# Layer-norm rstd spread across partitions: from fp32 identity matmuls to split fp32r diagonals built on GpSimd, with rescaled variance and new ordering

A Trainium2 kernel in raw Bass, reviewed for correctness before it was run.

## The reference

~~~python
import jax, jax.numpy as jnp
from jax import lax
import numpy as np
D_MODEL = 1024
BATCH = 1
SEQ = 4096
DEPTH = 1
DEC_BATCH = 1
DEC_SEQ = 32
PAST_LEN = 4096
CHUNK = 64
D_MIX = D_MODEL
D_A = D_MIX // 2
D_B = D_MIX - D_A
CONV_A = 3
CONV_B = 31
RMS_EPS = 1e-6
LN_EPS = 1e-5
D_IN = 4 * D_A + 3 * D_B
SPLITS = [D_A, 2 * D_A, 3 * D_A, 4 * D_A, 4 * D_A + D_B, 4 * D_A + 2 * D_B]
kernel_name = "hybrid_shortconv_conformerconv_stream_step"
def rms_norm(x, g):
    x32 = x.astype(jnp.float32)
    y = x32 * lax.rsqrt(jnp.mean(x32 * x32, axis=-1, keepdims=True) + RMS_EPS)
    return (y * g.astype(jnp.float32)).astype(x.dtype)
def layer_norm(x, g, b):
    x32 = x.astype(jnp.float32)
    mu = jnp.mean(x32, axis=-1, keepdims=True)
    xc = x32 - mu
    var = jnp.mean(xc * xc, axis=-1, keepdims=True)
    y = xc * lax.rsqrt(var + LN_EPS) * g.astype(jnp.float32) + b.astype(jnp.float32)
    return y.astype(x.dtype)
def causal_dwconv(hist, u, w):
    k1 = w.shape[0] - 1
    xp = jnp.concatenate([hist.astype(u.dtype), u], axis=1)
    y = lax.conv_general_dilated(
        xp, w[:, None, :].astype(u.dtype), window_strides=(1,), padding='VALID',
        dimension_numbers=('NWC', 'WIO', 'NWC'), feature_group_count=u.shape[-1])
    return y, xp[:, xp.shape[1] - k1:, :]
def mixer_layer(x, hist_a, hist_b, norm_g, w_in, conv_a_w, conv_b_w, conv_b_bias,
                ln_b_g, ln_b_b, w_out):
    hn = rms_norm(x, norm_g)
    proj = jnp.einsum('btd,de->bte', hn, w_in.astype(hn.dtype))
    h_a, b_a, c_a, z_a, a_b, g_b, z_b = jnp.split(proj, SPLITS, axis=-1)
    conv_a, new_a = causal_dwconv(hist_a, c_a * h_a, conv_a_w)
    out_a = b_a * conv_a * jax.nn.silu(z_a)
    v_b = a_b * jax.nn.sigmoid(g_b)
    conv_b, new_b = causal_dwconv(hist_b, v_b, conv_b_w)
    s_b = jax.nn.silu(layer_norm(conv_b + conv_b_bias.astype(conv_b.dtype), ln_b_g, ln_b_b))
    out_b = s_b * jax.nn.silu(z_b)
    mixed = jnp.concatenate([out_a, out_b], axis=-1)
    y = jnp.einsum('bte,ed->btd', mixed, w_out.astype(mixed.dtype))
    return x + y, new_a, new_b
def setup_inputs(seed: int = 0) -> dict:
    key = jax.random.key(seed)
    ks = jax.random.split(key, 14)
    f32 = jnp.float32
    return {
        "x_prompt": jax.random.normal(ks[0], (BATCH, SEQ, D_MODEL), f32),
        "x_sample": jax.random.normal(ks[1], (DEC_BATCH, DEC_SEQ, D_MODEL), f32),
        "state_conv_a": jax.random.normal(ks[2], (DEPTH, DEC_BATCH, CONV_A - 1, D_A), f32),
        "state_conv_b": 0.5 * jax.random.normal(ks[3], (DEPTH, DEC_BATCH, CONV_B - 1, D_B), f32),
        "norm_g": 1.0 + 0.02 * jax.random.normal(ks[4], (DEPTH, D_MODEL), f32),
        "w_in": jax.random.normal(ks[5], (DEPTH, D_MODEL, D_IN), f32) * D_MODEL ** -0.5,
        "conv_a_w": jax.random.normal(ks[6], (DEPTH, CONV_A, D_A), f32) * CONV_A ** -0.5,
        "conv_b_w": jax.random.normal(ks[7], (DEPTH, CONV_B, D_B), f32) * CONV_B ** -0.5,
        "conv_b_bias": 0.02 * jax.random.normal(ks[8], (DEPTH, D_B), f32),
        "ln_b_g": 1.0 + 0.02 * jax.random.normal(ks[9], (DEPTH, D_B), f32),
        "ln_b_b": 0.02 * jax.random.normal(ks[10], (DEPTH, D_B), f32),
        "w_out": jax.random.normal(ks[11], (DEPTH, D_MIX, D_MODEL), f32) * D_MIX ** -0.5,
        "final_norm_g": 1.0 + 0.02 * jax.random.normal(ks[12], (D_MODEL,), f32),
    }
def reference(x_prompt, x_sample, state_conv_a, state_conv_b, norm_g, w_in, conv_a_w,
              conv_b_w, conv_b_bias, ln_b_g, ln_b_b, w_out, final_norm_g):
    hp, hs = x_prompt, x_sample
    bp = x_prompt.shape[0]
    pa_list, pb_list, sa_list, sb_list = [], [], [], []
    for l in range(DEPTH):
        zero_a = jnp.zeros((bp, CONV_A - 1, D_A), hp.dtype)
        zero_b = jnp.zeros((bp, CONV_B - 1, D_B), hp.dtype)
        hp, pa, pb = mixer_layer(hp, zero_a, zero_b, norm_g[l], w_in[l], conv_a_w[l],
                                 conv_b_w[l], conv_b_bias[l], ln_b_g[l], ln_b_b[l], w_out[l])
        hs, sa, sb = mixer_layer(hs, state_conv_a[l], state_conv_b[l], norm_g[l], w_in[l],
                                 conv_a_w[l], conv_b_w[l], conv_b_bias[l], ln_b_g[l],
                                 ln_b_b[l], w_out[l])
        pa_list.append(pa); pb_list.append(pb); sa_list.append(sa); sb_list.append(sb)
    y_prompt = rms_norm(hp, final_norm_g)
    y_sample = rms_norm(hs, final_norm_g)
    new_conv_a_prompt = jnp.stack(pa_list, axis=0)
    new_conv_b_prompt = jnp.stack(pb_list, axis=0)
    new_conv_a_sample = jnp.stack(sa_list, axis=0)
    new_conv_b_sample = jnp.stack(sb_list, axis=0)
    return (y_prompt, y_sample, new_conv_a_prompt, new_conv_b_prompt, new_conv_a_sample, new_conv_b_sample)
_drawn_inputs = setup_inputs
def setup_inputs(seed=0):
    import zlib
    import numpy as np
    out = dict(_drawn_inputs(seed))
    spreads = {}
    factors = {'conv_b_bias': 6.37, 'ln_b_g': 8.0, 'ln_b_b': 8.0, 'final_norm_g': 2.888}
    for name, (base, spread) in spreads.items():
        noise = np.random.default_rng([zlib.crc32(name.encode()), seed]).standard_normal(out[name].shape)
        drawn = base * np.exp(spread * noise) if base else spread * noise
        out[name] = __import__('jax').numpy.asarray(drawn.astype(out[name].dtype))
    for name, factor in factors.items():
        out[name] = (out[name] * factor).astype(out[name].dtype)
    return out
~~~

## The kernel before

This version passed the check below.

Parts that the change does not touch are left out, as marked.

~~~python
import concourse.bass as bass
from concourse import mybir
from contextlib import ExitStack
F32 = mybir.dt.float32
F32R = mybir.dt.float32r
I32 = mybir.dt.int32
ALU = mybir.AluOpType
ACT = mybir.ActivationFunctionType
P = 128
D = 1024
KC = D // P
DA = 512
JT = DA // P
SEQ, SAMPLE = 4096, 32
KA, KB = 3, 31
HA, HB = KA - 1, KB - 1
RMS_EPS, LN_EPS = 1e-6, 1e-5
RMS_SCALE = D ** -0.5
BLOCKS = 9
TB = 460
PAD = BLOCKS * TB - SEQ - SAMPLE
S0, P0 = PAD, PAD + SAMPLE
TOK = BLOCKS * TB
RSTD_MOVES = 6
STAT_COLS = 4
STAT_ROWS = TB // STAT_COLS
HALF = KC // 2
HC = HALF * P
SECTION = {"h": 0, "b": 1, "c": 2, "z": 3, "a": 4, "g": 5, "zb": 6}
ORDER = [("ga", 0), ("zz", 0), ("hc", 0), ("ga", 1), ("bz", 0), ("hc", 1), ("bz", 1),
# ... lines 31 to 33 left out
UNITS = 5
PERIODS = UNITS * G14
II, III = G14, 4 * G14
PRODUCTS = 7 * (III - II)
# ... lines 38 to 45 left out
FIRST_TILES = [(n, t) for b in range(2) for n in range(2) for t in (2 * b, 2 * b + 1)]
TILE_AT = {nt: c + 1 for c, nt in enumerate(FIRST_TILES + [(n, t) for n in range(2, G14) for t in range(4)])}
# ... lines 48 to 53 left out
CHUNK_OF = [0, 4, 5, 1, 6, 7, 3]
P1, P5, P6, P2, P7, P3, P4 = range(7)
QA, QB, QD, QC = 0, 1, 2, 3
QUARTER = {"A": QA, "B": QB, "D": QD, "C": QC}
TILE_QUARTER = "ADBC"
# ... lines 59 to 90 left out
ACT_AT, DVE_AT, POOL_AT = numbered(act_ops), numbered(dve_ops), numbered(pool_ops)
FIRST_SCALED = [(0, "A"), (1, "A"), (1, "D"), (0, "B"), (1, "B"), (1, "C")]
SCALED_AT = {x: c + 1 for c, x in enumerate(FIRST_SCALED + [(n, q) for n in range(2, II) for q in scaled_ops(n)])}
# ... lines 94 to 102 left out
JOBS = UNITS * JT
ACC_W = [SAMPLE + HB + 2 * TB - P0, 2 * TB, 2 * TB, 2 * TB, TB]
CA_W = [SAMPLE + HA + 2 * TB - P0, 2 * TB, 2 * TB, 2 * TB, TB]
VW, UW = 968, 928
VP, UP = HB + SAMPLE + HB, HA + SAMPLE + HA
# ... lines 108 to 139 left out
TAPS_BEFORE, TAPS_AFTER, JOB_END, TAPS_LEFT = tap_plan()
def conv_sent(job):
    return 32 * (job + 1) if job < JT else 32 * JT + 16 * (job + 1 - JT)
OB = 512
RT = OB // P
OBLOCKS = SEQ // OB
PAIRS = SEQ // (2 * P)
ACC_BANK, STAT_BANK, SQUARE_BANK = 6, 7, 6
HI_ORDER = [0, 1, 3, 2, 4, 5, 6]
RING = [4, 5, 6, 7, 0, 1]
DEEP = len(RING)
RAW_E, RAW_F, STAGE = 2, 3, 8
RSTD_SLOT = 8
FIRST_BANKS, SUM_BANKS = [7, 5], [6, 5]
OUT_FORMS = [P1, P2, P3, P5, P7, P6, P4]
FORM_STEPS = JT * len(OUT_FORMS)
FORM_PERIODS = len(OUT_FORMS) + 1
FORM_START = II + 5
OUT_ADDS = {P1: (0, 0), P5: (1, 1), P6: (0, 1), P2: (0, 0), P7: (1, 1), P3: (0, 1), P4: (1, 0)}
FORM_PLACES = 8
LAST_BANKS = [(3, 4), (5, 7)]
# ... lines 161 to 165 left out
def build_program(nc, A):
    ctx = ExitStack()
    with ctx:
        def sb(name, shape, dt=F32, scope=ctx):
            return scope.enter_context(nc.sbuf_tensor(name, shape, dt))
        def sb_two(name, shape, scope=ctx):
            with ExitStack() as short:
                split = sb(name, shape, F32R, short)
            return split, sb(f"{name}_f32", shape, F32, scope)
        def sem(name):
            return ctx.enter_context(nc.semaphore(name))
        conv_d = nc.dram_tensor("conv_spill", [DA, TOK], F32).ap()
        zb_d = nc.dram_tensor("zb_spill", [DA, TOK], F32).ap()
        outa_d = nc.dram_tensor("outa_spill", [DA, TOK], F32).ap()
        rstd_d = nc.dram_tensor("rstd_spill", [1, BLOCKS * P * STAT_COLS], F32).ap()
        forms_d = nc.dram_tensor("weight_forms", [G14, P, 8 * 2 * HC], F32).ap()
        out_forms_d = nc.dram_tensor("out_weight_forms", [7, P, JT * 2 * DA], F32).ap()
# ... lines 183 to 185 left out
        wb = sb("conv_b_taps", [P, JT, KB])
        bias_b = sb("conv_b_bias_sb", [P, JT])
        wa = sb("conv_a_taps", [P, JT, KA])
        hist_b = sb("hist_b", [P, JT, HB])
        hist_a = sb("hist_a", [P, JT, HA])
        v_carry = sb("v_carry", [P, JT, HB])
        u_carry = sb("u_carry", [P, JT, HA])
        ln_g = sb("ln_g", [P, JT])
        ln_b = sb("ln_b", [P, JT])
        minus_half = sb("minus_half", [P, 1])
        eps = sb("rms_eps", [P, 1])
        ones = sb("ones", [P, 1])
        ln_eps = sb("ln_eps", [P, 1])
        var_cols = sb("ln_var_columns", [P, RT])
        rstd_cols = sb("ln_rstd_columns", [P, RT])
        x_sq_sum = sb("x_mean_square", [P, 2 * STAT_COLS])
        x_var = sb("x_mean_square_eps", [P, 2 * STAT_COLS])
        x_rs = sb("x_rstd_columns", [P, 2 * STAT_COLS])
        ssq = sb("half_row_mean_sq", [P, 4])
        mean_sq = sb("row_mean_sq_eps", [P, 4])
        rstd = sb("rstd", [P, 2])
        with ExitStack() as short:
            first_squares_0 = sb("first_squares", [P, KC, TB], F32, short)
        early = ExitStack()
        v = sb("v", [P, 2, VW], F32, early)
        acc = sb("conv_b_out", [P, 944], F32, early)
        sets = sb("sets", [P, 2, 4, TB], F32, early)
        ca = sb("conv_a_acc", [P, 2 * TB], F32, early)
        u = sb("u", [P, UW], F32, early)
        row = sb("x_row", [P, D], F32, early)
        spread = sb("rstd_spread", [P, TB + 4], F32, early)
# ... lines 217 to 244 left out
        FORMS = [ring[:, x, :, :] for x in early_places] + [fx0, fx1, ring[:, last_place, :, :]]
        FORMS_F32 = [ring_f32[:, x, :, :] for x in early_places] + [fx0_f32, fx1_f32, ring_f32[:, last_place, :, :]]
        ps = ctx.enter_context(nc.psum_tensor("ps", [P, 8, 512], F32))
# ... lines 248 to 265 left out
        def first_pair(n):
            return sets[:, n % 2, QA:QA + 2, :].rearrange("p b t -> p (b t)")
        def chunks(g, a, b, f32=False):
            if g % 2:
                return (ring_f32 if f32 else ring)[:, a:b, :, :]
# ... lines 271 to 391 left out
        fg_in = sem("final_gain_in")
        cb_in = [sem(f"conv_b_in_{s}") for s in range(2)]
        zb_in = sem("silu_zb_in")
        oa_first_in = sem("first_out_a_in")
        oa_in = sem("out_a_in")
        ln_sum = sem("ln_sums")
        ln_sum_hi = sem("ln_sum_hi")
        ln_sum_lo = sem("ln_sum_lo")
        ln = sem("ln_steps")
        ln_mean = sem("ln_mean")
        ln_sq = sem("ln_squares")
        ln_var = sem("ln_var")
        ln_cols_sum = sem("ln_columns_summed")
        ln_cols_var = sem("ln_columns_var")
        ln_cols_rstd = sem("ln_columns_rstd")
        ln_silu = sem("ln_silu")
        sums_made = sem("out_in_form_sums")
        form_hi = sem("out_in_form_hi")
        raw_lo = sem("out_in_raw_lo")
        sum_lo = sem("out_in_sum_lo")
        out_done = sem("out_products")
        x_rows_in = [sem(f"x_rows_in_{s}") for s in range(2)]
        h_add = sem("h_added")
        h_sq = sem("h_halves_squared")
        h_part = sem("h_mean_square_parts")
        h_rstd = sem("h_rstd")
        y_done = sem("y_done")
        sample_hi = sem("sample_rows_hi")
        sample_lo = sem("sample_rows_lo")
        last_half = sem("last_rows_half_multiplied")
        last_cross = sem("last_rows_times_low_weights")
# ... lines 423 to 516 left out
        def ln_cols(L):
            return S0 if L == OBLOCKS else P0 + L * OB
        def ln_width(L):
            return P if L == OBLOCKS else OB
        def is_last(L):
            return L == OBLOCKS
        def ln_event(L, step):
            at = {"centre": 1, "squares": 3, "normalised": 4}
            if L == 0:
                return at.get(step, 6)
            return 6 + 5 * (L - 1) + at.get(step, 5)
        def col_tiles(L):
            return 1 if is_last(L) else RT
        def cb_arrived(L):
# ... lines 531 to 545 left out
        def form_at(m, i):
            return 7 * m + i
        def form_part(m, i, part, f32=False):
            place = (FORMS_F32 if f32 else FORMS)[form_at(m, i) % FORM_PLACES]
            return place[:, part, :].rearrange("p (e t) -> p e t", e=JT)
# ... lines 551 to 574 left out
        FIRST_LN_SLOT = {"sums": 1, "sum_high": 3, "sum_low": 3, "mean": 4, "squares": 5, "square_sums": 6, "columns": 8,
                         "spread": 10, "silus": 11, "gate": 12}
        LN_SLOT = {"sums": -2, "sum_high": -2, "sum_low": -2, "mean": 1, "squares": 2, "square_sums": 3, "columns": 5,
# ... lines 578 to 586 left out
        def _(sp):
# ... lines 588 to 611 left out
            def send_rstd(w, b):
# ... lines 613 to 615 left out
                first = (BLK0 + TB * (2 * w + b - 1) - stat_at(2 * w + b)) // STAT_COLS
                sp.dma_start(dst, x_rs[first:first + STAT_ROWS, STAT_COLS * b:STAT_COLS * (b + 1)]).then_inc(rstd_out, 16)
            def spread_rstd(w, b):
                sp.wait_ge(rstd_out, 16 * stat_count(w, b))
                need(sp, x_scaled, 8 * (stat_count(w, b) - 1))
                at = P * STAT_COLS * (2 * w + b)
                sp.dma_start(spread[:, 0:TB], rstd_d[:, at:at + TB].to_broadcast([P, TB])).then_inc(x_spread, 16)
            def prepare_x(n, early):
                w, g = unit(n) + 1, x_step(n)
# ... lines 625 to 645 left out
            def store_weights(g):
                dst = forms_d[g].rearrange("p (c l m) -> p c l m", c=8, l=2)
                sp.wait_ge(w_lo_w, 2 * g + 2)
                for a, b in ((0, 2), (3, 4)):
                    sp.dma_start(dst[:, a:b], chunks(g, a, b).bitcast(F32)).then_inc(forms_out[0][g % 2], 16)
            def store_sums(g):
                dst = forms_d[g].rearrange("p (c l m) -> p c l m", c=8, l=2)
                sp.wait_ge(w_lo_s, 2 * g + 2)
                sp.dma_start(dst[:, 4:8], chunks(g, 4, 8).bitcast(F32)).then_inc(forms_out[1][g % 2], 16)
            def load_ring(g, c, slot):
                src = forms_d[g].rearrange("p (c l m) -> p c l m", c=8, l=2)
# ... lines 657 to 684 left out
            def store_out_form(e, j):
                sp.wait_ge(wr_lo, form_done(e, j))
                dst = out_forms_d[OUT_FORMS[j]].rearrange("p (e l m) -> p e l m", e=JT, l=2)[:, e]
                sp.dma_start(dst, ring[:, STAGE, :, :].bitcast(F32)).then_inc(wr_out, 16)
            def make_out_forms(n):
                if form_step(n - 1):
# ... lines 691 to 728 left out
            def store_conv(job):
# ... lines 730 to 732 left out
                if uu == 0:
                    sp.dma_start(dst[:, S0:P0], acc[:, 0:SAMPLE]).then_inc(conv_out, 16)
                    sp.dma_start(dst[:, P0:2 * TB], acc[:, SAMPLE + HB:ACC_W[0]]).then_inc(conv_out, 16)
                else:
                    at = 2 * TB * uu
                    sp.dma_start(dst[:, at:at + ACC_W[uu]], acc[:, 0:ACC_W[uu]]).then_inc(conv_out, 16)
            def store_convs(n):
                for job in range(JOBS):
# ... lines 741 to 744 left out
            def first_loads(g, c):
                if g in (2, 3) and c in (0, 2):
                    j = 2 * (g % 2) + c // 2
                    if j == 0:
                        sp.wait_ge(wr_out, 16 * FORM_STEPS)
                        sp.wait_ge(conv_out, conv_sent(7))
                    sp.dma_start(cb0[:, j, :], conv_d[P * j:P * (j + 1), ln_cols(0):ln_cols(0) + OB]).then_inc(cb_in[0], 16)
                if g == 11 and c == 1:
                    load_cb(1)
                if g == 13 and c == 1:
                    sp.wait_ge(zb_in, 32)
                    load_zb(1)
                if g == 11 and c in (0, 2):
                    if c == 0:
                        for s in range(2):
                            sp.wait_ge(spill_ab[s], ab_sent(2 * G14 + s))
                            sp.wait_ge(spill_dc[s], dc_sent(2 * G14 + s))
                        sp.wait_ge(ln, ln_event(0, "squares"))
                    else:
                        sp.wait_ge(ln_cols_sum, 1)
                    sp.dma_start(ta if c == 0 else tb[:, :, :], columns_of(zb_d, 0, OB)[:, c:c + 2]).then_inc(zb_in, 16)
                if g == 12 and c == 3:
                    sp.wait_ge(half_done, 51)
                    sp.dma_start(oa_first, columns_of(outa_d, 0, 2 * P)).then_inc(oa_first_in, 16)
                if g == 13 and c == 0:
                    sp.wait_ge(dve_made, DVE_AT[period_of("bz", 4, JT - 1), "z"])
                    sp.wait_ge(u_state, 16 * 8)
                    load_x_rows(0)
            def rows_of(R, name):
                return A[f"{name}_prompt"][P * R:P * (R + 1), :]
            def load_x_rows(m):
                if m >= 2:
                    sp.wait_ge(y_out[m % 2], 32 * (m // 2))
# ... lines 778 to 791 left out
            def load_zb(L):
                if L >= 2:
                    sp.wait_ge(ln, ln_event(L - 1, "gated"))
                w = ln_width(L)
                sp.dma_start(zb[:, :, 0:w], columns_of(zb_d, L, w)).then_inc(zb_in, 16)
# ... lines 797 to 892 left out
            load_x_rows(1)
            sp.dma_start(fgain[:, :], A["final_norm_g"].to_broadcast([P, D])).then_inc(fg_in, 16)
            for m in range(PAIRS):
                L = m // 2
# ... lines 897 to 906 left out
                    if t == 8 and L + 2 <= OBLOCKS:
                        load_cb(L + 2)
                    if t == (13 if L == 0 else 11) and L + 2 <= OBLOCKS:
                        load_zb(L + 2)
            for t in range(2):
                store_y(PAIRS - 1, t)
            sp.wait_ge(last_y, 2)
            sp.dma_start(A["y_sample"], last_gained).then_inc(last_out, 16)
            sp.wait_ge(last_out, 16)
            for s in range(2):
                sp.wait_ge(y_out[s], 16 * PAIRS)
        @block.gpsimd
        def _(pool):
            pool.memset(ones[:, :], 1.0).then_inc(ready0, 1)
            pool.memset(eps[:, :], RMS_EPS).then_inc(ready0, 1)
            pool.memset(ln_eps[:, :], LN_EPS).then_inc(ready0, 1)
            pool.memset(minus_half[:, :], -0.5).then_inc(ready0, 1)
            pool.memset(mean_w_f32[:, :], 1.0 / DA).then_inc(ready0, 1)
            pool.memset(ident[:, :], 0.0).then_inc(ready0, 1)
            pool.wait_ge(ready0, 6)
            pool.affine_select(out=ident[:, :], in_=ident[:, :], compare_op=ALU.not_equal, fill=1.0,
                               base=0, pattern=[[-1, P]], channel_multiplier=1).then_inc(ready0, 1)
            def row_rstd(m):
                two = lambda a: a.to_broadcast([P, 2])
                part, total = mean_sq[:, 0:2], mean_sq[:, 2:4]
                pool.wait_ge(h_sq, 4 * m + 2)
                pool.tensor_tensor(part, ssq[:, 0:4:2], two(eps[:, :]), ALU.add).then_inc(h_part, 1)
                pool.wait_ge(h_sq, 4 * m + 4)
                pool.wait_ge(h_part, 2 * m + 1)
                pool.tensor_tensor(total, ssq[:, 1:4:2], part, ALU.add).then_inc(h_part, 1)
                pool.wait_ge(h_part, 2 * m + 2)
# ... lines 938 to 972 left out
            def weight_sums(g):
# ... lines 974 to 979 left out
                pool.wait_ge(w_sum, 4 * g + 1)
                pool.tensor_tensor(low(5), low(4), w11, ALU.subtract).then_inc(w_sum, 1)
                pool.tensor_tensor(low(6), w11, w21, ALU.subtract).then_inc(w_sum, 1)
                pool.wait_ge(w_sum, 4 * g + 3)
                pool.tensor_tensor(low(7), w12, low(5), ALU.subtract).then_inc(w_sum, 1)
            def sums_low(g):
                pool.wait_ge(w_sum, 4 * g + 4)
                for h in range(2):
                    pool.wait_ge(w_hi_s, 2 * g + h + 1)
                    pool.tensor_tensor(chunks(g, 4 + 2 * h, 6 + 2 * h)[:, :, 1, :],
                                       chunks(g, 4 + 2 * h, 6 + 2 * h, True)[:, :, 1, :],
                                       chunks(g, 4 + 2 * h, 6 + 2 * h)[:, :, 0, :].bitcast(F32),
                                       ALU.subtract).then_inc(w_lo_s, 1)
            def late_low(r):
                pool.wait_ge(late_hi, r + 1)
                slot = late_slot(r)
                pool.tensor_tensor(ring[:, slot, 1, :], ring_f32[:, slot, 1, :], ring[:, slot, 0, :].bitcast(F32),
                                   ALU.subtract).then_inc(late_lo, 1)
            def edges(n):
                uu, q = unit(n), which(n)
# ... lines 1000 to 1043 left out
                else:
                    at = UP + BLK0 + TB - HA if uu == 0 else 2 * TB
                    pool.tensor_copy(u_carry[:, q, :], u[:, at:at + HA]).then_inc(pool_made, 1)
            def last_quarter(n):
                s = n % 2
                pool.wait_ge(copied_d, n - II + 1)
                pool.wait_ge(copied_c, n - II + 1)
                pool.tensor_tensor(sets[:, s, QC, :], sets[:, s, QC, :], sets[:, s, QD, :],
                                   ALU.add).then_inc(c22_made, 1)
            def sums(L):
                w, s = ln_width(L), L % 2
                pool.wait_ge(cb_in[s], cb_arrived(L))
                if L == 0:
                    pool.wait_ge(wr_out, 16 * FORM_STEPS)
                else:
                    pool.wait_ge(ln, ln_event(L - 1, "gated" if L == 1 else "squares"))
                pool.tensor_tensor(ta[:, :, 0:w], cb[s][:, 0:2, 0:w], cb[s][:, 2:4, 0:w],
                                   ALU.add).then_inc(ln_sum, 1)
                pool.wait_ge(ln_sum, 2 * L + 1)
                pool.tensor_tensor(ta[:, 0, 0:w], ta[:, 0, 0:w], ta[:, 1, 0:w], ALU.add).then_inc(ln_sum, 1)
            def sum_low(L):
                w = ln_width(L)
                pool.wait_ge(ln_sum_hi, L + 1)
                pool.tensor_tensor(ta_split[:, 0, 0:w], ta[:, 0, 0:w], ta_split[:, 1, 0:w].bitcast(F32),
                                   ALU.subtract).then_inc(ln_sum_lo, 1)
            def column_rstd(L):
                c = col_tiles(L)
                pool.wait_ge(ln_cols_var, L + 1)
                pool.tensor_tensor(rstd_cols[:, 0:c], var_cols[:, 0:c], minus_half[:, :].to_broadcast([P, c]),
                                   ALU.pow).then_inc(ln_cols_rstd, 1)
            def out_form_step(e, j):
                low, high = ring[:, STAGE, 1, :], ring[:, STAGE, 0, :].bitcast(F32)
                b11, b12 = ring_f32[:, RAW_E, 0, :], ring_f32[:, RAW_E, 1, :]
                b21, b22 = ring_f32[:, RAW_F, 0, :], ring_f32[:, RAW_F, 1, :]
                made = ring_f32[:, STAGE, 1, :]
                of = {P1: b11, P2: b21, P3: b22, P5: made, P7: b12, P6: b11, P4: b21}[OUT_FORMS[j]]
                if j < 3:
                    pool.wait_ge(wr_in, 32 * (e + 1))
                else:
                    if j == 3:
                        need(pool, wr_out, 16 * (form_done(e, j) - 1))
                    else:
                        pool.wait_ge(wr_sum, JT * e + j - 3)
                        pool.wait_ge(wr_lo, form_done(e, j - 1))
                    x, y, op = {3: (b12, b11, ALU.subtract), 4: (b22, b12, ALU.subtract), 5: (b12, b11, ALU.add),
                                6: (b21, b11, ALU.subtract)}[j]
                    pool.tensor_tensor(of, x, y, op).then_inc(wr_sum, 1)
                    pool.wait_ge(wr_sum, JT * e + j - 2)
                pool.wait_ge(wr_hi, form_done(e, j))
                pool.tensor_tensor(low, of, high, ALU.subtract).then_inc(wr_lo, 1)
            def form_low(m, i):
                pool.wait_ge(form_hi, form_at(m, i) + 1)
                of = {P1: out_a(m)[0], P2: out_b(m)[0], P4: out_b(m)[1]}[i]
                pool.tensor_tensor(form_part(m, i, 1), of, form_part(m, i, 0).bitcast(F32),
                                   ALU.subtract).then_inc(raw_lo, 1)
            def sample_low(x):
                pool.wait_ge(sample_hi, x + 1)
                part = slice(JT * x, JT * (x + 1))
                pool.tensor_tensor(sample_rows[:, part, 0:SAMPLE], (cb[0] if x else oa)[:, :, 0:SAMPLE],
                                   sample_rows[:, part, SAMPLE:2 * SAMPLE].bitcast(F32), ALU.subtract).then_inc(sample_lo, 1)
            def times_rstd(n):
                if n == 0 or unit(n) or kind(n) not in ("ga", "bz"):
# ... lines 1106 to 1167 left out
            for m in range(PAIRS):
                for i in range(7):
# ... lines 1170 to 1185 left out
                    if m == 0 and i == 6:
                        pool.wait_ge(ln, ln_event(1, "squares"))
                    if m + 1 < PAIRS and i == 6:
                        form_low(m + 1, P2)
# ... lines 1190 to 1194 left out
        def _(act):
            chan = lambda t: t.rearrange("(j p) k -> p j k", p=P)
            consts = [(wb[:, :, :], chan(A["conv_b_w"])), (wa[:, :, :], chan(A["conv_a_w"])),
                      (hist_b[:, :, :], chan(A["state_conv_b"])), (hist_a[:, :, :], chan(A["state_conv_a"])),
                      (bias_b[:, :], A["conv_b_bias"]),
                      (ln_g[:, :], A["ln_b_g"]), (ln_b[:, :], A["ln_b_b"])]
            act.wait_ge(ready0, 1)
            act.activation(ssq[:, 0:1], ones[:, :], ACT.Copy)
            for dst, src in consts:
                act.dma_start(dst, src).then_inc(const_in, 16)
            def first_square(b, ks):
                for k in ks:
# ... lines 1207 to 1210 left out
                    act.activation(first_square_of(b, k), st[:, 2 * b + k // HALF, k % HALF, :], ACT.Square,
                                   scale=RMS_SCALE).then_inc(first_sq, 1)
            def first_root_of(b):
                act.wait_ge(first_ms, b + 1)
# ... lines 1215 to 1231 left out
            def times_gain(w, e):
# ... lines 1233 to 1235 left out
                part = st[:, x, e % HALF, :]
                act.activation(part, part, ACT.Copy, scale=gain[:, k:k + 1]).then_inc(x_gain, 1)
            def squares_of_rows(n):
                w, g = unit(n) + 1, x_step(n)
# ... lines 1240 to 1266 left out
            def first_x_high(b, ks):
                act.wait_ge(gain_in, 16)
                for k in ks:
                    act.wait_ge(first_x_in[4 + k // HALF if b else k // 2 if k else 6], 16)
                    act.activation(standing_x(b, 0, k, k + 1)[:, 0, :], st[:, 2 * b + k // HALF, k % HALF, :],
                                   ACT.Copy, scale=gain[:, k:k + 1]).then_inc(x01_hi, 1)
            def form_high(w, i):
                x_slot_free(act, w, i)
# ... lines 1275 to 1287 left out
            FUNC = {"ga": ACT.Sigmoid, "zz": ACT.Silu, "hc": ACT.Copy, "bz": ACT.Silu}
# ... lines 1289 to 1302 left out
            def first_tap_of_conv_a(n):
# ... lines 1304 to 1307 left out
                if j:
                    act.wait_ge(dve_made, DVE_AT[period_of("bz", 0, j - 1), "z"])
                act.activation(ca[:, 0:w], u[:, 0:w], ACT.Copy, scale=wa[:, j, 0:1]).then_inc(first_conv_a, 1)
            def copy(n, i, quarter, copied):
                bank = set_banks(n)[0 if i == P5 else 2]
# ... lines 1313 to 1340 left out
            def form_high_of(m, i):
# ... lines 1342 to 1346 left out
                else:
                    act.wait_ge(ln, ln_event(m // 2, "gated"))
                of = {P1: out_a(m)[0], P2: out_b(m)[0], P4: out_b(m)[1], P5: sum_bank(0), P7: sum_bank(0),
                      P6: sum_bank(1), P3: sum_bank(1)}[i]
                act.activation(form_part(m, i, 0), of, ACT.Copy).then_inc(form_hi, 1)
            def sample_high(x):
# ... lines 1353 to 1355 left out
                else:
                    act.wait_ge(ln, ln_event(OBLOCKS, "gated"))
                part = slice(JT * x, JT * (x + 1))
                act.activation(sample_rows[:, part, SAMPLE:2 * SAMPLE], (cb[0] if x else oa)[:, :, 0:SAMPLE],
                               ACT.Copy).then_inc(sample_hi, 1)
            def squares(L):
                w, s = ln_width(L), L % 2
                act.wait_ge(ln, ln_event(L, "centre"))
                act.activation(tb[:, :, 0:w], cb[s][:, 0:2, 0:w], ACT.Square).then_inc(ln_sq, 1)
                act.wait_ge(ln_mean, L + 1)
                act.activation(ta[:, :, 0:w], cb[s][:, 2:4, 0:w], ACT.Square).then_inc(ln_sq, 1)
            def sum_high(L):
                w = ln_width(L)
                act.wait_ge(ln_sum, 2 * L + 2)
                act.activation(ta_split[:, 1, 0:w], ta[:, 0, 0:w], ACT.Copy).then_inc(ln_sum_hi, 1)
            def column_var(L):
                c = col_tiles(L)
                act.wait_ge(ln_cols_sum, L + 1)
                act.activation(var_cols[:, 0:c], ps[:, STAT_BANK, 0:c], ACT.Identity, scale=1.0 / DA,
                               bias=ln_eps[:, :]).then_inc(ln_cols_var, 1)
            def silus(L):
                w, s = ln_width(L), L % 2
                act.wait_ge(ln, ln_event(L, "normalised"))
                for j in range(JT):
                    act.activation(cb[s][:, j, 0:w], cb[s][:, j, 0:w], ACT.Silu, scale=ln_g[:, j:j + 1],
                                   bias=ln_b[:, j:j + 1]).then_inc(ln_silu, 1)
            def half_square(m, i):
                row, half = OUT_ADDS[i]
                act.wait_ge(h_add, added(m, i))
                if m == 0:
                    act.wait_ge(taps_done, KB * JOBS)
                need(act, h_sq, 4 * m + [P2, P7, P3, P4].index(i))
                act.activation(ps[:, SQUARE_BANK, :], h_part_of(m, i), ACT.Square, scale=RMS_SCALE,
                               accum_out=ssq[:, 2 * row + (half if row == 0 else 1 - half):
# ... lines 1390 to 1553 left out
            def last_square(h):
# ... lines 1555 to 1558 left out
                act.activation(ps[0:SAMPLE, SQUARE_BANK, :], last_rows[:, DA * h:DA * (h + 1)], ACT.Square,
                               scale=RMS_SCALE, accum_out=ssq[0:SAMPLE, h:h + 1]).then_inc(last_sq, 1)
            sum_of_high(0)
            last_square(0)
# ... lines 1563 to 1569 left out
            act.wait_ge(last_rstd, 1)
            act.activation(last_gained[:, DA:], last_gained[:, DA:], ACT.Copy, scale=rstd[0:SAMPLE, 0:1]).then_inc(last_y, 1)
        @block.vector
        def _(dve):
            def first_x_low(b, ks):
                for k in ks:
                    dve.wait_ge(x01_hi, x01_parts(b, k))
                    high = standing_x(b, 0, k, k + 1)[:, 0, :].bitcast(F32)
                    dve.scalar_tensor_tensor(standing_x(b, 1, k, k + 1)[:, 0, :], st[:, 2 * b + k // HALF, k % HALF, :],
                                             gain[:, k:k + 1], high, ALU.mult, ALU.subtract).then_inc(x01_lo, 1)
            def sum_first_squares(b):
                part, total = lambda k: first_square_of(b, k), ps[:, SUM_BANKS[b], 0:TB]
# ... lines 1582 to 1602 left out
            def first_weights_low(c):
                for f in range(2):
                    x = 2 * f + c
                    dve.wait_ge(w_hi_w if c else first_w_hi, f + 1)
                    dve.tensor_tensor(chunks(0, x, x + 1)[:, 0, 1, :], raw_chunk(0, x),
                                      chunks(0, x, x + 1)[:, 0, 0, :].bitcast(F32),
                                      ALU.subtract).then_inc(w_lo_w if c else first_w_lo, 1)
            def scale_tile(n, t):
                squared = kind(n) == "hc" and n < RSTD_MOVES
# ... lines 1612 to 1621 left out
            def weights_low(g, fs=range(2)):
                for f in fs:
                    dve.wait_ge(w_hi_w, 2 * g + f + 1)
                    dve.tensor_tensor(chunks(g, 2 * f, 2 * f + 2)[:, :, 1, :], raw_weights(g, f),
                                      chunks(g, 2 * f, 2 * f + 2)[:, :, 0, :].bitcast(F32),
                                      ALU.subtract).then_inc(w_lo_w, 1)
            def form_sum(w, step):
                if step == 0:
                    x_slot_free(dve, w, P5)
                    dve.wait_ge(x_scaled, 16 * w)
                    dve.tensor_tensor(xf_f32[:, P5, HALF:, :], st[:, 2, :, :], st[:, 0, :, :],
                                      ALU.subtract).then_inc(xf_sum, 1)
                    return
                dve.wait_ge(xf_sum, 4 * (w - 1) + step)
                if step == 1:
                    dve.tensor_tensor(st[:, 2, :, :], st[:, 3, :, :], st[:, 2, :, :],
                                      ALU.subtract).then_inc(xf_sum, 1)
                elif step == 2:
                    dve.wait_ge(xf_lo, 7 * (w - 1) + P1 + 1)
                    dve.tensor_tensor(st[:, 0, :, :], st[:, 2, :, :], st[:, 0, :, :], ALU.add).then_inc(xf_sum, 1)
                else:
                    dve.wait_ge(xf_lo, 7 * (w - 1) + P2 + 1)
                    dve.tensor_tensor(st[:, 1, :, :], st[:, 1, :, :], st[:, 0, :, :],
                                      ALU.subtract).then_inc(xf_sum, 1)
            def form_low(w, i):
                dve.wait_ge(xf_hi, 14 * (w - 1) + 2 * HI_ORDER.index(i) + 2)
                src = {P1: 0, P2: 1, P3: 3, P7: 2, P6: 0, P4: 1}.get(i)
                of = xf_f32[:, P5, HALF:, :] if i == P5 else st[:, src, :, :]
                dve.tensor_tensor(xf[:, i, HALF:, :], of, xf[:, i, 0:HALF, :].bitcast(F32),
                                  ALU.subtract).then_inc(xf_lo, 1)
            def x8_low(h):
                dve.wait_ge(x8_hi, 2 * h + 2)
                dve.wait_ge(product_done, product(III - 1, P5))
                k = slice(HALF * h, HALF * (h + 1))
                dve.tensor_tensor(xf[:, 1, k, :], st[:, h, :, :], xf[:, 0, k, :].bitcast(F32),
                                  ALU.subtract).then_inc(x8_lo, 1)
            def first_tile_sums(n):
                s, (b3, b2, b1) = n % 2, set_banks(n)
# ... lines 1660 to 1847 left out
            def low_of(m, i, x):
                high_made(m, i)
                dve.tensor_tensor(form_part(m, i, 1), sum_bank(x), form_part(m, i, 0).bitcast(F32),
                                  ALU.subtract).then_inc(sum_lo, 1)
            def first_lows_of(m):
                a11, a21 = out_a(m)
                low_of(m, P5, 0)
                dve.wait_ge(sum_lo, sum_made(m, P5))
                dve.tensor_tensor(sum_bank(0), a11, a21, ALU.subtract).then_inc(sums_made, 1)
                low_of(m, P6, 1)
            def last_lows_of(m):
                dve.wait_ge(sum_lo, sum_made(m, P6))
                dve.tensor_tensor(sum_bank(1), out_b(m)[0], sum_bank(1), ALU.subtract).then_inc(sums_made, 1)
                if m == 2:
                    add_product(1, P4)
# ... lines 1863 to 1873 left out
            first_x_low(1, range(KC))
            dve.wait_ge(ready0, 7)
            dve.tensor_copy(mean_w[:, :], mean_w_f32[:, :]).then_inc(mean_w_ready, 1)
            make_first_rstd(0)
            dve.wait_ge(first_sum, KC - 1)
# ... lines 1879 to 2036 left out
        def _(pe):
            def split_product(out, terms, start=True, stop=True, goes_on=False):
                mm = None
                for x, (ahi, alo, bhi, blo) in enumerate(terms):
# ... lines 2041 to 2048 left out
            def standing_part(n, t, ks):
# ... lines 2050 to 2061 left out
                if ks[-1] == KC - 1:
                    mm.then_inc(tile_done, 1)
            def standing_tile(n, t):
                if t < 2:
# ... lines 2066 to 2133 left out
                    split_product(ps[:, bank_of(n, t), 0:TB], terms, h == 0, h == 1).then_inc(half_done, 1)
            def mean(L):
                w, dst = ln_width(L), ps[:, STAT_BANK, :]
                pe.wait_ge(ln_sum_lo, L + 1)
                if L:
                    pe.wait_ge(ln, ln_event(L - 1, "normalised"))
                pe.matmul(dst[:, 0:w], mean_w[:, :], ta_split[:, 1, 0:w], start=True, stop=False)
                pe.matmul(dst[:, 0:w], mean_w[:, :], ta_split[:, 0, 0:w], start=False, stop=True).then_inc(ln_mean, 1)
            def column_sums(L):
                pe.wait_ge(ln, ln_event(L, "squares"))
                for c in range(col_tiles(L)):
                    mm = pe.matmul(ps[:, STAT_BANK, c:c + 1], tb[:, 0, P * c:P * (c + 1)], ones[:, :],
                                   start=True, stop=True)
                mm.then_inc(ln_cols_sum, 1)
            def column_spread(L):
                pe.wait_ge(ln_cols_rstd, L + 1)
                for c in range(col_tiles(L)):
                    mm = pe.matmul(ps[:, STAT_BANK, P * c:P * (c + 1)], rstd_cols[:, c:c + 1].to_broadcast([P, P]),
                                   ident[:, :], start=True, stop=True)
                mm.then_inc(ln_var, 1)
            def first_mean_square(b):
                pe.wait_ge(first_sum, (KC - 1) * (b + 1))
                pe.matmul(ps[:, FIRST_BANKS[b], 0:TB], ones[:, :].to_broadcast([P, P]), first_sum_of_squares(b),
                          start=True, stop=True).then_inc(first_ms, 1)
            def keep_busy(count):
                for _ in range(count):
                    pe.matmul(ps[:, 5, 0:P], ident[:, :], ident[:, :], start=True, stop=True)
            pe.wait_ge(ready0, 7)
            keep_busy(16)
            for k in range(KC):
                for t in range(2):
                    standing_part(0, t, [k])
            for t in range(2):
                standing_tile(1, t)
            first_mean_square(0)
# ... lines 2169 to 2217 left out
            def sample_product(h):
# ... lines 2219 to 2221 left out
                for x, (row, i, e) in enumerate(parts):
                    mm = pe.matmul(ps[0:2 * SAMPLE, main, :], sample_rows[:, row, 0:2 * SAMPLE], out_weights(i, e)[0],
                                   start=x == 0, stop=x == len(parts) - 1)
                mm.then_inc(last_half, 1)
                for x, (row, i, e) in enumerate(parts):
                    mm = pe.matmul(ps[0:SAMPLE, cross, :], sample_rows[:, row, SAMPLE:2 * SAMPLE], out_weights(i, e)[1],
                                   start=x == 0, stop=x == len(parts) - 1)
                mm.then_inc(last_cross, 1)
            for m in range(PAIRS):
                for i in range(7):
# ... lines 2232 to 2240 left out
            sample_product(0)
            pe.wait_ge(ln, ln_event(OBLOCKS, "normalised"))
            sample_product(1)
def kernel(**inputs):
# ... lines 2245 to 2278 left out
    for name, a in arrays.items():
        feed[f"in_{name}"] = a
        A[name] = nc.dram_tensor(f"in_{name}", a.shape, _mybir.dt.from_np(a.dtype), kind="ExternalInput").ap()
    for name, shape in outs.items():
        A[name] = nc.dram_tensor(f"out_{name}", shape, F32, kind="ExternalOutput").ap()
# ... lines 2284 to 2289 left out
~~~

## The change

The layer-norm reciprocal deviation has one token per partition and must become one row repeated on all partitions. Instead of up to four fp32 matmuls against `ident`, GpSimd splits the column into a rounded high part and a low part and multiplies each into diagonals held in the idle `ta` buffer. Two fp32r matmuls with the existing `mean_w` then spread the whole block. Since `mean_w` holds 1/DA, the variance and epsilon are pre-divided by DA² so that the spread value is unchanged.

~~~diff
--- before.py
+++ after.py
@@ -197,8 +197,9 @@
         ones = sb("ones", [P, 1])
         ln_eps = sb("ln_eps", [P, 1])
         var_cols = sb("ln_var_columns", [P, RT])
         rstd_cols = sb("ln_rstd_columns", [P, RT])
+        rstd_parts, rstd_parts_f32 = sb_two("ln_rstd_parts", [P, 2, RT])
         x_sq_sum = sb("x_mean_square", [P, 2 * STAT_COLS])
         x_var = sb("x_mean_square_eps", [P, 2 * STAT_COLS])
         x_rs = sb("x_rstd_columns", [P, 2 * STAT_COLS])
         ssq = sb("half_row_mean_sq", [P, 4])
@@ -403,8 +404,9 @@
         ln_var = sem("ln_var")
         ln_cols_sum = sem("ln_columns_summed")
         ln_cols_var = sem("ln_columns_var")
         ln_cols_rstd = sem("ln_columns_rstd")
+        ln_diagonal = sem("ln_rstd_diagonals")
         ln_silu = sem("ln_silu")
         sums_made = sem("out_in_form_sums")
         form_hi = sem("out_in_form_hi")
         raw_lo = sem("out_in_raw_lo")
@@ -758,9 +760,9 @@
                     if c == 0:
                         for s in range(2):
                             sp.wait_ge(spill_ab[s], ab_sent(2 * G14 + s))
                             sp.wait_ge(spill_dc[s], dc_sent(2 * G14 + s))
-                        sp.wait_ge(ln, ln_event(0, "squares"))
+                        sp.wait_ge(ln_var, 1)
                     else:
                         sp.wait_ge(ln_cols_sum, 1)
                     sp.dma_start(ta if c == 0 else tb[:, :, :], columns_of(zb_d, 0, OB)[:, c:c + 2]).then_inc(zb_in, 16)
                 if g == 12 and c == 3:
@@ -918,9 +920,9 @@
         @block.gpsimd
         def _(pool):
             pool.memset(ones[:, :], 1.0).then_inc(ready0, 1)
             pool.memset(eps[:, :], RMS_EPS).then_inc(ready0, 1)
-            pool.memset(ln_eps[:, :], LN_EPS).then_inc(ready0, 1)
+            pool.memset(ln_eps[:, :], LN_EPS / DA ** 2).then_inc(ready0, 1)
             pool.memset(minus_half[:, :], -0.5).then_inc(ready0, 1)
             pool.memset(mean_w_f32[:, :], 1.0 / DA).then_inc(ready0, 1)
             pool.memset(ident[:, :], 0.0).then_inc(ready0, 1)
             pool.wait_ge(ready0, 6)
@@ -1055,9 +1057,12 @@
                 pool.wait_ge(cb_in[s], cb_arrived(L))
                 if L == 0:
                     pool.wait_ge(wr_out, 16 * FORM_STEPS)
                 else:
-                    pool.wait_ge(ln, ln_event(L - 1, "gated" if L == 1 else "squares"))
+                    if L == 1:
+                        pool.wait_ge(ln, ln_event(0, "gated"))
+                    else:
+                        pool.wait_ge(ln_var, L)
                 pool.tensor_tensor(ta[:, :, 0:w], cb[s][:, 0:2, 0:w], cb[s][:, 2:4, 0:w],
                                    ALU.add).then_inc(ln_sum, 1)
                 pool.wait_ge(ln_sum, 2 * L + 1)
                 pool.tensor_tensor(ta[:, 0, 0:w], ta[:, 0, 0:w], ta[:, 1, 0:w], ALU.add).then_inc(ln_sum, 1)
@@ -1070,8 +1075,19 @@
                 c = col_tiles(L)
                 pool.wait_ge(ln_cols_var, L + 1)
                 pool.tensor_tensor(rstd_cols[:, 0:c], var_cols[:, 0:c], minus_half[:, :].to_broadcast([P, c]),
                                    ALU.pow).then_inc(ln_cols_rstd, 1)
+                pool.wait_ge(ln_cols_rstd, 3 * L + 1)
+                pool.tensor_copy(rstd_parts[:, 0, 0:c], rstd_cols[:, 0:c]).then_inc(ln_cols_rstd, 1)
+                pool.wait_ge(ln_cols_rstd, 3 * L + 2)
+                pool.tensor_tensor(rstd_parts_f32[:, 1, 0:c], rstd_cols[:, 0:c], rstd_parts_f32[:, 0, 0:c],
+                                   ALU.subtract).then_inc(ln_cols_rstd, 1)
+                pool.wait_ge(ln_cols_rstd, 3 * L + 3)
+                diagonals = ident[:, :].unsqueeze(1).to_broadcast([P, c, P])
+                for part in range(2):
+                    pool.tensor_tensor(ta_split[:, part, 0:P * c].rearrange("p (c t) -> p c t", c=c), diagonals,
+                                       rstd_parts_f32[:, part, 0:c].unsqueeze(2).to_broadcast([P, c, P]),
+                                       ALU.mult).then_inc(ln_diagonal, 1)
             def out_form_step(e, j):
                 low, high = ring[:, STAGE, 1, :], ring[:, STAGE, 0, :].bitcast(F32)
                 b11, b12 = ring_f32[:, RAW_E, 0, :], ring_f32[:, RAW_E, 1, :]
                 b21, b22 = ring_f32[:, RAW_F, 0, :], ring_f32[:, RAW_F, 1, :]
@@ -1370,9 +1386,9 @@
                 act.activation(ta_split[:, 1, 0:w], ta[:, 0, 0:w], ACT.Copy).then_inc(ln_sum_hi, 1)
             def column_var(L):
                 c = col_tiles(L)
                 act.wait_ge(ln_cols_sum, L + 1)
-                act.activation(var_cols[:, 0:c], ps[:, STAT_BANK, 0:c], ACT.Identity, scale=1.0 / DA,
+                act.activation(var_cols[:, 0:c], ps[:, STAT_BANK, 0:c], ACT.Identity, scale=1.0 / DA ** 3,
                                bias=ln_eps[:, :]).then_inc(ln_cols_var, 1)
             def silus(L):
                 w, s = ln_width(L), L % 2
                 act.wait_ge(ln, ln_event(L, "normalised"))
@@ -2145,13 +2161,12 @@
                     mm = pe.matmul(ps[:, STAT_BANK, c:c + 1], tb[:, 0, P * c:P * (c + 1)], ones[:, :],
                                    start=True, stop=True)
                 mm.then_inc(ln_cols_sum, 1)
             def column_spread(L):
-                pe.wait_ge(ln_cols_rstd, L + 1)
-                for c in range(col_tiles(L)):
-                    mm = pe.matmul(ps[:, STAT_BANK, P * c:P * (c + 1)], rstd_cols[:, c:c + 1].to_broadcast([P, P]),
-                                   ident[:, :], start=True, stop=True)
-                mm.then_inc(ln_var, 1)
+                w, dst = ln_width(L), ps[:, STAT_BANK, :]
+                pe.wait_ge(ln_diagonal, 2 * L + 2)
+                pe.matmul(dst[:, 0:w], mean_w[:, :], ta_split[:, 0, 0:w], start=True, stop=False)
+                pe.matmul(dst[:, 0:w], mean_w[:, :], ta_split[:, 1, 0:w], start=False, stop=True).then_inc(ln_var, 1)
             def first_mean_square(b):
                 pe.wait_ge(first_sum, (KC - 1) * (b + 1))
                 pe.matmul(ps[:, FIRST_BANKS[b], 0:TB], ones[:, :].to_broadcast([P, P]), first_sum_of_squares(b),
                           start=True, stop=True).then_inc(first_ms, 1)
~~~

## The check

The check is the build for the chip, then a run in the instruction-level simulator with its race detector on. The run must end, and the outputs must be finite and agree with the reference within bounds. The ways it can end:

A. it passes
B. a data race: two accesses to the same memory (SBUF, PSUM or DRAM) that nothing orders, a PSUM bank conflict among them
C. a semaphore race: a wait that different increments can meet, or an increment or clear that is not ordered with a wait and can change what the wait sees
D. deadlock or hang: instructions wait on each other for ever, whether the build finds the cycle, the simulator stops, or the run times out
E. NaN or inf turns up in an output or on the way
F. wrong values: finite, but they differ from the reference by more than the check allows
G. a read of memory that was never written or still holds another tile's data, or an access out of bounds
H. the build refuses the kernel: no space, an operand or instruction that the hardware rules do not allow, or a check of the builder such as low-precision accumulation
I. the chip stops the program with an error

## The review, before the run

**Scale.** `column_var` now forms sum/DA³ + eps/DA², which is (var + eps)/DA². The power -0.5 gives DA·rstd, and `mean_w` = 2⁻⁹ removes the DA exactly. The constants 7.5e-9 and 3.8e-11 are normal fp32 values. The visible code reads `ln_eps` only in `column_var`.

**Layout.** `diagonals` repeats `ident[k,t]` over c, and the other operand repeats `rstd[k,c]` over t. Column P·c+t therefore has one nonzero row, k = t. The sum over partitions gives rstd[t,c]/DA on every output row, the same layout as the old matmuls. Width P·c equals `ln_width(L)`: 512 for c = 4, and 128 for the last block.

**Precision.** High is rounded by the copy into the F32R view, and low is the fp32 remainder, rounded when its diagonal is written. The other terms are zeros. This is the split that `mean` already relies on. If the GpSimd copy did not round, low would be zero and accuracy would fall; `sum_low` already writes F32R from this engine, so that is unlikely.

**GpSimd chain.** `ln_cols_rstd` gains three increments per block, and the waits are 3L+1, 3L+2 and 3L+3. The copy, subtract and multiplies each follow their producer's completion, so the GPSIMD reference page's warning that consecutive Pool instructions are no barrier between cores is met. `ln_diagonal` gains two per block and PE waits for 2L+2. No other visible wait uses `ln_cols_rstd`. `ident` was finished under `ready0` = 7, which PE waited for, and GpSimd is ordered after PE through `ln_cols_sum` and `ln_cols_var`.

**Buffer `ta`.** This is the main new hazard.
- Before the diagonals: the squares in `ta` are consumed by the step that raises `ln` to "squares". `column_sums` waits for that, then come `ln_cols_sum`, `ln_cols_var` and the GpSimd writes.
- After: PE reads both planes, then raises `ln_var`. `sums(L)` for L ≥ 2 waits `ln_var >= L`, meaning `column_spread(L-1)` is complete. `sums(1)` waits for "gated" of block 0, which is later still. The DMA of zb into `ta` now waits `ln_var >= 1`.
- `rstd_parts` is rewritten only after the next `ln_cols_var`, which follows PE's wait on the previous diagonals.

Each replaced wait is at least as late as the old one, so no earlier ordering is lost.

**PSUM bank 7.** ACT's read of the column sums precedes the spread through the GpSimd chain. The pair uses start then accumulate over the same columns with nothing between. The next `mean` still waits for "normalised".

**Deadlock.** The SP wait at g = 11, c = 0 moves from "squares" to the spread. If the spread comes before PE's tiles of g = 11, PE needs weight chunks of groups up to 10, queued before group 11. GpSimd's column step should need only chunks queued before that SP wait. The likely cost is a stall, though the exact SP program is not shown. In later blocks "columns" is 5 and `sums` is -2, which is 12 in the preceding frame, so `column_rstd(L-1)` precedes `sums(L)` on GpSimd.

**Build.** The new tensor takes 32 bytes per partition, plus one semaphore. The large buffers (`xf`, `st`, `ring`, `sets`, `v` and the like) appear to come near the roughly 208 KiB the SBUF page calls usable, so space is a small risk. The three-dimensional broadcast patterns stay within each partition. The two rhs planes are written through the F32R view.

The place deserving least trust is the later SP wait at g = 11, followed by hidden end-of-kernel users of `ta`.

A 81%, B 4%, C 1%, D 5%, E 1%, F 3%, G 1%, H 4%, I 0%.

Forecast: A

## The result

The version read memory that it had not written, or went out of bounds.

~~~text
RuntimeError: Attempt to read data for sbuf tensor ln_rstd_parts_f32 (id: 26) accessed memory that's potentially conflicting with
  - ln_rstd_parts (line 170, 
~~~

## The repair

A later version passed the same check. Against the failing version:

~~~diff
--- before.py
+++ after.py
@@ -192,19 +192,19 @@
         u_carry = sb("u_carry", [P, JT, HA])
         ln_g = sb("ln_g", [P, JT])
         ln_b = sb("ln_b", [P, JT])
         minus_half = sb("minus_half", [P, 1])
         eps = sb("rms_eps", [P, 1])
         ones = sb("ones", [P, 1])
         ln_eps = sb("ln_eps", [P, 1])
         var_cols = sb("ln_var_columns", [P, RT])
         rstd_cols = sb("ln_rstd_columns", [P, RT])
-        rstd_parts, rstd_parts_f32 = sb_two("ln_rstd_parts", [P, 2, RT])
+        rstd_high = sb("ln_rstd_columns_high", [P, RT], F32R)
         x_sq_sum = sb("x_mean_square", [P, 2 * STAT_COLS])
         x_var = sb("x_mean_square_eps", [P, 2 * STAT_COLS])
         x_rs = sb("x_rstd_columns", [P, 2 * STAT_COLS])
         ssq = sb("half_row_mean_sq", [P, 4])
         mean_sq = sb("row_mean_sq_eps", [P, 4])
         rstd = sb("rstd", [P, 2])
         with ExitStack() as short:
             first_squares_0 = sb("first_squares", [P, KC, TB], F32, short)
         early = ExitStack()
@@ -1071,27 +1071,27 @@
                 pool.wait_ge(ln_sum_hi, L + 1)
                 pool.tensor_tensor(ta_split[:, 0, 0:w], ta[:, 0, 0:w], ta_split[:, 1, 0:w].bitcast(F32),
                                    ALU.subtract).then_inc(ln_sum_lo, 1)
             def column_rstd(L):
                 c = col_tiles(L)
                 pool.wait_ge(ln_cols_var, L + 1)
                 pool.tensor_tensor(rstd_cols[:, 0:c], var_cols[:, 0:c], minus_half[:, :].to_broadcast([P, c]),
                                    ALU.pow).then_inc(ln_cols_rstd, 1)
                 pool.wait_ge(ln_cols_rstd, 3 * L + 1)
-                pool.tensor_copy(rstd_parts[:, 0, 0:c], rstd_cols[:, 0:c]).then_inc(ln_cols_rstd, 1)
+                pool.tensor_copy(rstd_high[:, 0:c], rstd_cols[:, 0:c]).then_inc(ln_cols_rstd, 1)
                 pool.wait_ge(ln_cols_rstd, 3 * L + 2)
-                pool.tensor_tensor(rstd_parts_f32[:, 1, 0:c], rstd_cols[:, 0:c], rstd_parts_f32[:, 0, 0:c],
+                pool.tensor_tensor(var_cols[:, 0:c], rstd_cols[:, 0:c], rstd_high[:, 0:c].bitcast(F32),
                                    ALU.subtract).then_inc(ln_cols_rstd, 1)
                 pool.wait_ge(ln_cols_rstd, 3 * L + 3)
                 diagonals = ident[:, :].unsqueeze(1).to_broadcast([P, c, P])
-                for part in range(2):
+                for part, column in enumerate((rstd_high[:, 0:c].bitcast(F32), var_cols[:, 0:c])):
                     pool.tensor_tensor(ta_split[:, part, 0:P * c].rearrange("p (c t) -> p c t", c=c), diagonals,
-                                       rstd_parts_f32[:, part, 0:c].unsqueeze(2).to_broadcast([P, c, P]),
+                                       column.unsqueeze(2).to_broadcast([P, c, P]),
                                        ALU.mult).then_inc(ln_diagonal, 1)
             def out_form_step(e, j):
                 low, high = ring[:, STAGE, 1, :], ring[:, STAGE, 0, :].bitcast(F32)
                 b11, b12 = ring_f32[:, RAW_E, 0, :], ring_f32[:, RAW_E, 1, :]
                 b21, b22 = ring_f32[:, RAW_F, 0, :], ring_f32[:, RAW_F, 1, :]
                 made = ring_f32[:, STAGE, 1, :]
                 of = {P1: b11, P2: b21, P3: b22, P5: made, P7: b12, P6: b11, P4: b21}[OUT_FORMS[j]]
                 if j < 3:
                     pool.wait_ge(wr_in, 32 * (e + 1))
~~~

## Why

**How the two names come about.** `sb_two` makes two separate tensors, not one tensor with two views. It allocates `split` inside `with ExitStack() as short:`. That scope closes, and `sb(f"{name}_f32", shape, F32, scope)` then allocates a tensor of the same size, which can take the bytes just released. For the added line, `rstd_parts` is the F32R tensor whose scope has ended, and `rstd_parts_f32` is the F32 tensor allocated after it. The message names exactly this pair: a read for `ln_rstd_parts_f32`, in conflict with `ln_rstd_parts`. Line 170 of the printed code is the `return` inside `sb`, where such tensors are allocated.

**Order of events, on GpSimd in `column_rstd`.** The counts below are for the first trip, L = 0.
1. The power writes `rstd_cols` and raises `ln_cols_rstd` to 1.
2. `pool.tensor_copy(rstd_parts[:, 0, 0:c], rstd_cols[:, 0:c])` writes plane 0 under the name `ln_rstd_parts` and raises it to 2.
3. The subtract waits for 3·0+2 = 2, then reads `rstd_parts_f32[:, 0, 0:c]`. The bytes were last written under the other tensor, and the simulator refuses a read of bytes that still belong to an earlier tensor.

So the refusal is not about order: the wait is there and is met. It is about the name through which the bytes are read. The multiply with `part` = 0 reads the same plane through the same wrong name. It needs the count 3 that the subtract supplies, so it comes later. Plane 1 is both written and read as `rstd_parts_f32`, so it breaks no such rule.

**The convention in the rest of the kernel.** In the lines printed, a value written through the F32R name and needed as fp32 is read back through that name with a bitcast. `sum_low` reads `ta_split[:, 1, 0:w].bitcast(F32)`. `late_low` reads `ring[:, slot, 0, :].bitcast(F32)` next to `ring_f32[:, slot, 1, :]`, which is a different plane.

**What the repair does.** It drops the pair and allocates one F32R tensor, `rstd_high`. The copy writes it, and both the subtract and the multiply with `part` = 0 read `rstd_high[:, 0:c].bitcast(F32)`. The reading name is now the writing name, and this removes the fault.

The low part moves to `var_cols`. The power has already read that buffer by then, because the copy waits for 3L+1 and the subtract for 3L+2. This move replaces the storage the pair provided; plane 1 was not the offending plane. A smaller change would keep the pair and read plane 0 as `rstd_parts[:, 0, 0:c].bitcast(F32)` in both places (not run).

The repair leaves the rescaled epsilon and variance, the new `ln_var` waits and the new `column_spread` as they were. That version passed, so they were not at fault. The semaphore counts are also unchanged.

**Cure or silence.** The repair makes the code obey the ownership rule. It adds no ordering that was missing.

**Not settled.** The message is cut short and names no instruction. That the subtract raised it follows from the order of the code.

## On a chip

Probably only the checker objects: if the two tensors lie at the same address, as `sb_two` and the message suggest, the read would return the rounded high part, whose write the wait on `ln_cols_rstd` already covers. This rests on the code alone; no skill page treats the matter and no run on a chip is shown.

## The review in hindsight

The review missed the fault and gave G 1%. The step that let it through is "High is rounded by the copy into the F32R view, and low is the fp32 remainder", followed by "This is the split that `mean` already relies on." Both are right about the values, but they treat `rstd_parts` and `rstd_parts_f32` as two views of one tensor. The review does not mention `sb_two`, which is printed and shows two allocations, the first inside a scope that closes before the second.

The comparison with the existing split was made on arithmetic only. `sum_low`, which the review cites, reads the high part as `ta_split[:, 1, 0:w].bitcast(F32)` and not through `ta`. Setting that operand beside `rstd_parts_f32[:, 0, 0:c]` would have shown the difference.

"The copy, subtract and multiplies each follow their producer's completion" is true, but it closes a race, not a question of who owns the bytes. The checks of scale, counts and the reuse of `ta` agree with the repaired version, which kept those lines and passed. The least-trusted place, the later wait at g = 11, was not the trouble.

## What to carry to other kernels

When a helper returns two names for one piece of memory, read the helper: two allocations at one address are two tensors to the simulator, and a finished write under one does not license a read under the other. For each new read, find the last write to those bytes and check that it used the same name, with a bitcast for another dtype. When a change copies an idiom already in the kernel, compare the operands literally with an existing use, not only the arithmetic and the waits.
